# A change to a kernel

A Trainium2 kernel in raw Bass. Each change is traced through the code before it is run; then its result is given, and at the end why.

## The inputs

From the reference program:

~~~python
D_MODEL = 1024
BATCH = 1
SEQ = 256
DEPTH = 2
DEC_BATCH = 8
DEC_SEQ = 4
PAST_LEN = 2048
PAGE_SIZE = 128
CHUNK = 128
A_GROUPS = 8
A_GROUP_DIM = 128
D_A = A_GROUPS * A_GROUP_DIM
D_B = D_MODEL
CONV_W = 31
N_MEM = 256
M_HEADS = 4
M_HEAD_DIM = 256
D_M = M_HEADS * M_HEAD_DIM
PEER_HEADS = 8
PEER_KEY_DIM = 128
PEER_HALF = PEER_KEY_DIM // 2
N_KEYS = 128
N_EXPERTS = N_KEYS * N_KEYS
PEER_TOPK = 16
PEER_BLOCK = 256
EPS = 1e-6
SPLITS = [D_A, 2 * D_A, 2 * D_A + D_B, 2 * D_A + 2 * D_B, 2 * D_A + 2 * D_B + D_M,
          2 * D_A + 2 * D_B + D_M + D_MODEL, 2 * D_A + 2 * D_B + D_M + 2 * D_MODEL]
D_IN = 2 * D_A + 2 * D_B + D_M + 3 * D_MODEL
kernel_name = 'hybrid_sgu_conformer_peer_decoder_step'
_drawn_inputs = setup_inputs
def setup_inputs(seed: int = 0) -> dict:
    key = jax.random.key(seed)
    ks = iter(jax.random.split(key, 40))
    f32 = jnp.float32
    def nrm(shape, scale):
        return jax.random.normal(next(ks), shape, f32) * scale
    def gain(shape):
        return 1.0 + 0.05 * jax.random.normal(next(ks), shape, f32)
    return {
        'x_prompt': nrm((BATCH, SEQ, D_MODEL), 1.0),
        'x_sample': nrm((DEC_BATCH, DEC_SEQ, D_MODEL), 1.0),
        'mem_prompt': nrm((BATCH, N_MEM, D_MODEL), 1.0),
        'cache_mem_k': nrm((DEPTH, DEC_BATCH, N_MEM, M_HEADS, M_HEAD_DIM), 1.0),
        'cache_mem_v': nrm((DEPTH, DEC_BATCH, N_MEM, M_HEADS, M_HEAD_DIM), 1.0),
        'state_conv': nrm((DEPTH, DEC_BATCH, CONV_W - 1, D_B), 0.5),
        'norm_mix_g': gain((DEPTH, D_MODEL)),
        'w_in': nrm((DEPTH, D_MODEL, D_IN), D_MODEL ** -0.5),
        'a_ln_g': gain((DEPTH, D_A)),
        'a_ln_b': nrm((DEPTH, D_A), 0.02),
        'a_ws': nrm((DEPTH, A_GROUPS, CHUNK, CHUNK), 0.5 * CHUNK ** -0.5),
        'a_bs': gain((DEPTH, A_GROUPS, CHUNK)),
        'b_conv_w': nrm((DEPTH, CONV_W, D_B), CONV_W ** -0.5),
        'b_conv_b': nrm((DEPTH, D_B), 0.02),
        'b_ln_g': gain((DEPTH, D_B)),
        'b_ln_b': nrm((DEPTH, D_B), 0.02),
        'mem_norm_g': gain((DEPTH, D_MODEL)),
        'w_mem_k': nrm((DEPTH, D_MODEL, D_M), D_MODEL ** -0.5),
        'w_mem_v': nrm((DEPTH, D_MODEL, D_M), D_MODEL ** -0.5),
        'w_o_a': nrm((DEPTH, D_A, D_MODEL), D_A ** -0.5),
        'w_o_b': nrm((DEPTH, D_B, D_MODEL), D_B ** -0.5),
        'w_o_m': nrm((DEPTH, D_M, D_MODEL), D_M ** -0.5),
        'w_out': nrm((DEPTH, D_MODEL, D_MODEL), 0.5 * D_MODEL ** -0.5),
        'norm_ffn_g': gain((DEPTH, D_MODEL)),
        'peer_wq': nrm((DEPTH, D_MODEL, PEER_HEADS * PEER_KEY_DIM), D_MODEL ** -0.5),
        'peer_keys': nrm((DEPTH, PEER_HEADS, 2, N_KEYS, PEER_HALF), PEER_HALF ** -0.5),
        'peer_u': nrm((DEPTH, N_EXPERTS, D_MODEL), D_MODEL ** -0.5),
        'peer_v': nrm((DEPTH, N_EXPERTS, D_MODEL), (PEER_HEADS * PEER_TOPK) ** -0.5),
        'final_norm_g': gain((D_MODEL,)),
    }
def setup_inputs(seed=0):
    import zlib
    import numpy as np
    out = dict(_drawn_inputs(seed))
    spreads = {}
    factors = {'a_ln_b': 2.787,
     'a_bs': 4.172,
     'b_conv_b': 4.812,
     'b_ln_g': 3.731,
     'b_ln_b': 8.0,
     'norm_ffn_g': 3.812}
    for name, (base, spread) in spreads.items():
        noise = np.random.default_rng([zlib.crc32(name.encode()), seed]).standard_normal(out[name].shape)
        drawn = base * np.exp(spread * noise) if base else spread * noise
        out[name] = __import__('jax').numpy.asarray(drawn.astype(out[name].dtype))
    for name, factor in factors.items():
        out[name] = (out[name] * factor).astype(out[name].dtype)
    return out
~~~

## The kernel

This version passes the check below. Parts that the changes do not touch are left out, as marked.

~~~python
from contextlib import ExitStack
import numpy as np
import concourse.bass as bass
from concourse import mybir
F32 = mybir.dt.float32
U32 = mybir.dt.uint32
ALU = mybir.AluOpType
ACT = mybir.ActivationFunctionType
AX = mybir.AxisListType
P = 128
DEPTH = 2
D = 1024
# ... lines 13 to 15 left out
TILES = 3
# ... lines 17 to 20 left out
EPS = 1e-6
PH, NK, TOPK = 8, 128, 16
NEXP = NK * NK
NEG = -3.0e38
PORTIONS = 2 * DEPTH
COLS = (P, P + T_S)
TB = ((0,), (1, 2))
GROUPS = (4, 5)
STEPS = (8, 10)
FIRST = [sum(STEPS[i % 2] for i in range(m)) for m in range(PORTIONS + 1)]
NSTEP = FIRST[PORTIONS]
PAIRS = 8
SLOTS = 5
SCORE_SLOTS = 10
GROUP = []
# ... lines 36 to 71 left out
RUN = ("ids", "cmax", "gexp", "scaled", "dots", "gel", "diag", "v_used", "xrep", "xadd")
# ... lines 73 to 80 left out
def parts(p):
# ... lines 82 to 91 left out
    out = [("rows", 4), ("tr", 6)] + some("glu", h, *range(8))
# ... lines 93 to 116 left out
LEAD, TAIL = 2, 10
DENSE = ("glu", "mk", "mv", "q", "O", "va", "ua", "sg", "mg", "out")
TURN = []
# ... lines 120 to 122 left out
def emptied(m, name):
    last = TURN[m % 2][name][1]
    kind, i = last.rstrip("0123456789"), int(last[len(last.rstrip("0123456789")):])
    of, k = {"glu": ("glu", i + 1), "mk": ("kt", i + 1), "mv": ("vm", i + 1), "q": ("q", i + 1), "va": ("va", i + 1),
             "ua": ("ua", i + 1), "sg": ("ya", i + 1), "mg": ("mg", i + 1), "out": ("xo", i + 1), "O": ("o", i + 1)}[kind]
    return of, at(of, m, k)
def reach(m, u):
    last = PAIRS * STEPS[(m - 1) % 2] - TAIL
    place = PLACE[m % 2]
    if u >= last:
        return place.get(f"sc{u - last + 1}", 1e9)
    if m == 1:
        return place["glu1"] + (place["sc1"] - place["glu1"]) * (u + 1) / (last + 1)
    return place["sc1"] * (u - LEAD) / (last - LEAD)
# ... lines 137 to 142 left out
def build(nc, x_in, consts_in, mem_in, cache_in, state_in, w_in, small_in, vecs_in, fing_in, ws_in, wss_in,
          keys_in, uv_in, y_out, memk_out, memv_out, convp_out, convs_out, vn_out):
    with ExitStack() as ctx:
        def sb(name, shape, dt=F32):
            return ctx.enter_context(nc.sbuf_tensor(name, shape, dt))
        def sem(name):
            return ctx.enter_context(nc.semaphore(name))
        S = {name: sem("s_" + name) for name in tuple(PER) + RUN}
        w_landed = [sem(f"w_landed{i}") for i in range(RING)]
        uv_landed = [sem(f"uv_landed{i}") for i in range(SLOTS)]
        x_landed = [sem(f"x_landed{t}") for t in range(TILES)]
        early_landed = [sem(f"early_landed{i}") for i in range(len(EARLY))]
        consts_landed, small_landed = sem("consts_landed"), sem("small_landed")
        mem_landed, state_landed, ws_landed = sem("mem_landed"), sem("state_landed"), sem("ws_landed")
        k_stored, v_stored, k_landed, v_landed = sem("k_stored"), sem("v_stored"), sem("k_landed"), sem("v_landed")
# ... lines 158 to 163 stand in the diff
        ring = [ring_region[:, 2 * D * i:2 * D * (i + 1)] for i in range(RING)]
        x = sb("x", [P, TILES, D])
        consts = sb("consts", [P, 2 * P + 32 + 16])
        ident, ones = consts[:, 0:P], consts[:, P:2 * P]
        fold = consts[:, 2 * P:2 * P + 32]
        iota16 = consts[:, 2 * P + 32:2 * P + 48]
        small = sb("small", [P, KB * CONV_W + 5 * KB])
        wconv = small[:, 0:KB * CONV_W].rearrange("p (c w) -> p c w", c=KB)
        g_mix, g_mem, conv_b, bln_g, bln_b = (small[:, KB * (CONV_W + i):KB * (CONV_W + i + 1)] for i in range(5))
        vecs = sb("vecs", [P, P])
        BS, LN_G, LN_B, FFN_G = (slice(32 * i, 32 * i + KB) for i in range(4))
        def feature(name):
            return sb(name, [P, KB, COLS[1]])
# ... lines 177 to 181 left out
        y_rows_buf = [yMA[:, :, :].rearrange("p c t -> p (c t)")[:, 0:D], yB[:, :, :].rearrange("p c t -> p (c t)")[:, 0:D],
                      merged_flat[0:T_S, 0:D]]
        rb_mem = merged_flat[:, 0:M]
        ext_p = sb("ext_p", [P, KB, PAST + P])
        ext_s_flat = sb("ext_s", [P, KB * NSEQ * (PAST + DSEQ)])[:, :]
# ... lines 187 to 191 left out
        sg = sb("sg", [P, 2, COLS[1]])
        rb = sb("rb", [P, COLS[1]])
        taps_s = merged_flat[:, 0:T_S * CONV_W].rearrange("p (n t w) -> p n t w", n=NSEQ, t=DSEQ)
        phase = sb("phase", [P, 4 * D])
        xrep = [sb(f"xrep{i}", [P, D]) for i in range(2)]
        xr_own = [phase[:, 0:D], phase[0:T_S, D:2 * D]]
        xr_first = [xrep[1][:, :], xrep[0][0:T_S, :]]
        kT = phase[:, 0:2 * D].rearrange("p (c t) -> p c t", c=KB)
        vmem = phase[:, 2 * D:4 * D].rearrange("p (m d) -> p m d", m=2)
        vn = [phase[:, 0:D], phase[0:T_S, D:2 * D]]
        wsT = phase[:, 2 * D:3 * D].rearrange("p (g t) -> p g t", g=KB)
        wsS = phase[0:T_S, 3 * D:3 * D + KB * T_S].rearrange("p (g t) -> p g t", g=KB)
        csq = phase[:, 0:KB * COLS[1]].rearrange("p (c t) -> p c t", c=KB)
        pqT = phase[:, 0:KB * COLS[1]].rearrange("p (c t) -> p c t", c=KB)
        xnf_s = phase[0:T_S, KB * COLS[1]:KB * COLS[1] + D]
        fing = phase[:, 0:D]
        xnf_p = sb("xnf", [P, D])
        xnf = [xnf_p[:, :], xnf_s]
        scores = sb("scores", [P, SCORE_SLOTS, 256])
        pick = sb("pick", [P, 512 + 244])
# ... lines 212 to 215 left out
            return pick[:, taken[0] - n:taken[0]]
        top_v, top_if, cand_v, ab_f = cut(32), cut(32), cut(16), cut(32)
        pick_k = ab_f
        eid_f, gexp, gate, hid, gel = cut(16), cut(16), cut(32), cut(32), cut(32)
        gsum, grec, ncmax = cut(1), cut(1), cut(1)
        diag = sb("diag", [P, 4, 2, 32])
        gated_fold = sb("gated_fold", [P, 2 * PAIRS, 32])
        stat = sb("stat", [P, 60])
        ssq, msq, rt, rstd = (stat[:, 3 * i:3 * i + 3] for i in range(4))
        rsum, rmax, nmax, rinv = (stat[:, 12 + 2 * i:14 + 2 * i] for i in range(4))
# ... lines 226 to 231 stand in the diff
        top_i = idx_u[:, 32:64]
        cand_i = idx_u[:, 64:80]
        ab_u = idx_u[:, 80:112]
        bank = [ctx.enter_context(nc.psum_tensor(f"bank{i}", [P, 512], F32)) for i in range(8)]
        vbank, turn, s_bank, t_bank = bank[0:2], bank[2:5], bank[5:7], bank[7]
        def score_bank(m, k):
            return (t_bank, turn[1] if m else vbank[1]) if k % 2 else s_bank
        block = ctx.enter_context(nc.Block())
        ROWS = (P, T_S)
        def landed(m, kind, i):
            if (m, kind, i) in EARLY:
                return early_landed[i], 16
# ... lines 244 to 249 left out
        def buf(m, kind, i):
            if (m, kind, i) in EARLY:
                return uvbuf[6 + i]
            return ring[ITEM[m, kind, i] % RING]
        @block.sync
        def _(sp):
# ... lines 256 to 274 left out
            for m in range(PORTIONS):
                l, p = m // 2, m % 2
                rows_l = slice(P * l, P * (l + 1))
# ... lines 278 to 284 left out
                for n, it in enumerate(items(m)):
# ... lines 286 to 295 left out
                    if p == 1 and n == 8:
# ... lines 297 to 299 left out
                        sp.dma_start(phase[:, 0:2 * D], memk_out[rows_l, :]).then_inc(k_landed, 16)
# ... lines 301 to 307 left out
                    if p == 0 and (kind, i) == ("mv", 2):
                        sp.wait_ge(S["kt"], at("kt", m, 4))
                        sp.dma_start(memk_out[rows_l, :], phase[:, 0:2 * D]).then_inc(k_stored, 16)
                    if p == 0 and (kind, i) == ("va", 3):
                        sp.wait_ge(S["vm"], at("vm", m, 4))
                        sp.dma_start(memv_out[rows_l, :], phase[:, 2 * D:4 * D]).then_inc(v_stored, 16)
                    if m == 0 and (kind, i) == ("mv", 0):
                        for _, _, c in EARLY:
                            r = WROW["glu", c]
                            sp.dma_start(uvbuf[6 + c], w_in[P * r:P * (r + 1), :]).then_inc(early_landed[c], 16)
                    if p == 0 and (kind, i) == ("out", 0):
                        sp.wait_ge(S["pe_sgu"], at("pe_sgu", m + 1, 0))
                        sp.dma_start(phase[:, 2 * D:4 * D], memv_out[rows_l, :]).then_inc(v_landed, 16)
# ... lines 321 to 323 left out
                        sp.dma_start(wsT, ws_in[rows_l, :].rearrange("p (g t) -> p g t", g=KB)).then_inc(ws_landed, 16)
                        if p:
                            sp.dma_start(wsS, wss_in[T_S * l:T_S * (l + 1), :].rearrange("p (g t) -> p g t", g=KB)).then_inc(ws_landed, 16)
                    if p and (kind, i) == ("ua", 1):
                        sp.wait_ge(S["ln_done"], at("ln_done", m, 2))
                        sp.dma_start(vn_out[T_S * l:T_S * (l + 1), :], vn[1]).then_inc(vn_stored, 16)
            sp.wait_ge(S["pe_sc"], at("pe_sc", PORTIONS, 0))
            sp.dma_start(fing, fing_in).then_inc(fing_landed, 16)
            sp.wait_ge(y_rows, 1)
            sp.dma_start(y_out[:, 0:D], y_rows_buf[0]).then_inc(y_stored, 16)
            sp.wait_ge(y_rows, 2)
# ... lines 335 to 348 stand in the diff
                s, k, b = t // PAIRS, t % PAIRS, t % SLOTS
                pool.wait_ge(S["ids"], s + 1)
                if t in (3, 4):
# ... lines 352 to 357 stand in the diff
                        out=uvbuf[2 * b + i], out_offset=None, in_=uv_in,
                        in_offset=bass.IndirectOffsetOnAxis(ap=ids[:, c:c + 1], axis=0),
                    ).then_inc(uv_landed[b], 16)
            def mixing(m):
                l, p = m // 2, m % 2
                place = PLACE[p]
                yield place["tr"]
                if m:
                    pool.wait_ge(S["conv"], at("conv", m, 0))
                if p == 0:
# ... lines 368 to 389 left out
            first = stepper(mixing(1))
            first(PLACE[1]["tr"])
            for t in range(SLOTS):
                gather(t)
            for m in range(PORTIONS):
                mix = first if m == 0 else stepper(mixing(m + 1)) if m + 1 < PORTIONS else None
                for u in range(PAIRS * STEPS[m % 2]):
                    t = PAIRS * FIRST[m] + u
                    if t + SLOTS < PAIRS * NSTEP:
                        gather(t + SLOTS)
# ... lines 400 to 402 left out
        def _(act):
            def A(out, in_, func, name, bias=0.0, scale=1.0, accum=None):
                ins = nc.scalar.activation(out, in_, func, bias=bias, scale=scale, **({} if accum is None else {"accum_out": accum}))
                return ins.then_inc(S[name], 1)
            def norm_rows(m):
                if m >= 2:
                    act.wait_ge(S["pe_sc"], at("pe_sc", m, 0))
                for i, t in enumerate(TB[m % 2]):
                    r = ROWS[i]
                    act.wait_ge(x_landed[t], 16)
                    if m >= 2:
                        act.wait_ge(S["xadd"], sum(GROUPS[j % 2] for j in range(m - 1)))
                    A((xr_first if m == 1 else xr_own)[i], x[0:r, t], ACT.Square, "sq", accum=ssq[0:r, t:t + 1])
                for i, t in enumerate(TB[m % 2]):
                    r = ROWS[i]
                    act.wait_ge(S["ms"], at("ms", m, i + 1))
                    A(rt[0:r, t:t + 1], msq[0:r, t:t + 1], ACT.Sqrt, "rt")
            def mixing(m):
                l, p = m // 2, m % 2
                place, nt, tiles = PLACE[p], COLS[p], TB[p]
                yield place["rows"]
                if m != 1:
                    norm_rows(m)
                for c in range(KB):
# ... lines 427 to 433 left out
                    if p == 0 and c == 1:
                        act.wait_ge(mem_landed, 16 * (l + 1))
                        act.wait_ge(S["pe_xt"], at("pe_xt", m, 2))
                        A(kT, memT, ACT.Square, "memsq")
                    if p == 0 and c == 3:
                        act.wait_ge(S["memvar"], at("memvar", m, 1))
                        A(rb_mem, rb_mem, ACT.Sqrt, "rt_mem")
# ... lines 441 to 605 left out
                for i, t in enumerate(tiles):
                    r = ROWS[i]
                    act.wait_ge(S["ms_f"], at("ms_f", m, i + 1))
                    A(rt[0:r, t:t + 1], msq[0:r, t:t + 1], ACT.Sqrt, "rt_f")
# ... lines 610 to 633 left out
            def repeat_rows(gg, i):
                m, t, _, r0 = GROUP[gg]
                if i == 0:
                    act.wait_ge(S["xfrow"], at("xfrow", m + 1, 0))
                    if gg == 0:
                        act.wait_ge(S["pe_xt"], at("pe_xt", 1, 3))
                    if gg >= 2:
                        act.wait_ge(S["dots"], 2 * PAIRS * (gg - 1))
                ins = nc.scalar.activation(xrep[gg % 2][32 * i:32 * (i + 1), :], xnf[1 if t == 2 else 0][r0:r0 + 32], ACT.Copy)
# ... lines 643 to 647 left out
            def diags(t):
                s, k = t // PAIRS, t % PAIRS
                act.wait_ge(S["gel"], t + 1)
                act.wait_ge(S["scaled"], 2 * s + k // 4 + 1)
                if t >= 4:
                    act.wait_ge(S["v_used"], t - 3)
                for i in range(2):
                    c = 2 * k + i
                    ins = nc.scalar.activation(diag[:, t % 4, i], gated_fold[:, c], ACT.Copy, scale=gel[:, 16 * (s % 2) + c:16 * (s % 2) + c + 1])
                ins.then_inc(S["diag"], 1)
            before = sum(GROUPS[i % 2] for i in range(PORTIONS - 1))
            def final(t, rows, groups):
                act.wait_ge(S["pe_sc"], at("pe_sc", PORTIONS, 0))
                act.wait_ge(S["xadd"], groups)
                nc.scalar.activation(y_rows_buf[t][rows], x[rows, t], ACT.Square, accum_out=ssq[rows, t:t + 1]).then_inc(sq_y, 1)
            def final_root(t, rows, j):
                act.wait_ge(ms_y, j + 1)
                nc.scalar.activation(rt[rows, t:t + 1], msq[rows, t:t + 1], ACT.Sqrt).then_inc(rt_y, 1)
            act.wait_ge(one_set, 1)
            nc.scalar.activation(root_one, one, ACT.Sqrt)
# ... lines 668 to 671 left out
            first = stepper(mixing(1))
            for m in range(PORTIONS):
                mix = first if m == 0 else stepper(mixing(m + 1)) if m + 1 < PORTIONS else None
                for u in range(PAIRS * STEPS[m % 2]):
                    t = PAIRS * FIRST[m] + u
                    s, k = t // PAIRS, t % PAIRS
# ... lines 678 to 681 left out
                    if k == 2 and s + 1 < NSTEP:
                        gate_exp(s + 1)
                    if s % 2 == 0 and k >= 4 and s // 2 + 1 < len(GROUP):
                        repeat_rows(s // 2 + 1, k - 4)
                    if mix:
                        mix(reach(m + 1, u - 1))
                    if m == PORTIONS - 1 and u == 20:
                        final(0, slice(0, P), before)
                        final_root(0, slice(0, P), 0)
                    if m == PORTIONS - 1 and u == 24:
                        final(2, slice(0, T_S), before + 1)
                        final_root(2, slice(0, T_S), 1)
                    if m == PORTIONS - 1 and u == 70:
# ... lines 695 to 702 stand in the diff
            def norm_rows(m):
                for i, t in enumerate(TB[m % 2]):
                    r = ROWS[i]
                    dve.wait_ge(S["sq"], at("sq", m, i + 1))
                    V.tensor_scalar(msq[0:r, t:t + 1], ssq[0:r, t:t + 1], 1.0 / D, EPS, ALU.mult, ALU.add).then_inc(S["ms"], 1)
                for i, t in enumerate(TB[m % 2]):
                    r = ROWS[i]
                    dve.wait_ge(S["rt"], at("rt", m, i + 1))
                    V.reciprocal(rstd[0:r, t:t + 1], rt[0:r, t:t + 1])
                    dve.drain()
                    V.tensor_scalar((xr_first if m == 1 else xr_own)[i], x[0:r, t], rstd[0:r, t:t + 1], None, ALU.mult).then_inc(S["xrow"], 1)
            def mixing(m):
                l, p = m // 2, m % 2
                place, nt, tiles = PLACE[p], COLS[p], TB[p]
                def convolve(c0, taps):
                    for w in taps:
                        dve.drain()
                        for c in range(c0, c0 + 4):
                            if w == 0:
                                V.tensor_scalar(yB[:, c, 0:P], ext_p[:, c, 0:P], wconv[:, c, 0:1], conv_b[:, c:c + 1], ALU.mult, ALU.add)
                            else:
                                ins = V.scalar_tensor_tensor(out=yB[:, c, 0:P], in0=ext_p[:, c, w:w + P], scalar=wconv[:, c, w:w + 1],
                                                             in1=yB[:, c, 0:P], op0=ALU.mult, op1=ALU.add)
                            if w == CONV_W - 1 and c == KB - 1:
                                ins.then_inc(S["conv"], 1)
                def sample_taps(c):
                    dve.drain()
                    for t in range(DSEQ):
                        V.tensor_tensor(taps_s[:, :, t], ext_s[:, c, :, t:t + CONV_W],
                                        wconv[:, c].unsqueeze(1).to_broadcast([P, NSEQ, CONV_W]), ALU.mult)
                    dve.drain()
                    V.tensor_reduce(yB[:, c, P:P + T_S], taps_s[:, :, :, :].rearrange("p n t w -> p (n t) w"), AX.X, ALU.add)
# ... lines 735 to 740 left out
                yield place["rows"]
# ... lines 742 to 745 left out
                for i in range(2):
                    dve.wait_ge(S["pe_xt"], at("pe_xt", m, i + 1))
                    V.tensor_tensor(xnT[:, 4 * i:4 * i + 4, 0:P], turn[i][:, :].rearrange("p (k t) -> p k t", k=4),
                                    g_mix[:, 4 * i:4 * i + 4].unsqueeze(2).to_broadcast([P, 4, P]), ALU.mult).then_inc(S["xnt"], 1)
                if p:
                    dve.wait_ge(S["pe_xt"], at("pe_xt", m, 3))
                    V.tensor_tensor(xnT[:, :, P:P + T_S], turn[2][:, 0:256].rearrange("p (k t) -> p k t", k=8),
                                    g_mix.unsqueeze(2).to_broadcast([P, KB, T_S]), ALU.mult).then_inc(S["xnt"], 1)
                for c in range(KB):
# ... lines 755 to 766 left out
                    ins = V.tensor_tensor(ext_p[:, c, PAST:], val[:, 0:P], sg[:, c % 2, 0:P], ALU.mult)
                    if p:
                        ins = V.tensor_tensor(ext_s[:, c, :, PAST:], val[:, P:nt].rearrange("p (n t) -> p n t", n=NSEQ),
                                              sg[:, c % 2, P:nt].rearrange("p (n t) -> p n t", n=NSEQ), ALU.mult)
                    ins.then_inc(S["glu"], 1)
                    if p == 0 and c == 2:
                        dve.wait_ge(S["pe_memsq"], at("pe_memsq", m, 1))
                        V.tensor_scalar(rb_mem, s_bank[0][:, 0:M], 1.0 / D, EPS, ALU.mult, ALU.add).then_inc(S["memvar"], 1)
                    if p == 0 and c == 4:
                        dve.wait_ge(S["rt_mem"], at("rt_mem", m, 1))
                        V.reciprocal(rb_mem, rb_mem)
                        dve.drain()
                        for k in range(KB):
                            V.scalar_tensor_tensor(out=memT[:, k], in0=memT[:, k], scalar=g_mem[:, k:k + 1], in1=rb_mem,
                                                   op0=ALU.mult, op1=ALU.mult).then_inc(S["memn"], 1)
                def att_max(h):
# ... lines 783 to 785 left out
                    V.tensor_reduce(rmax[:, j:j + 1], s_bank[j][:, 0:M], AX.X, ALU.max)
                    dve.drain()
                    V.tensor_scalar(nmax[:, j:j + 1], rmax[:, j:j + 1], -HD ** -0.5, None, ALU.mult).then_inc(S["nm"], 1)
                def att_norm(h):
# ... lines 790 to 792 left out
                    dve.drain()
                    V.tensor_scalar(prob[j], prob[j], rinv[:, j:j + 1], None, ALU.mult).then_inc(S["p"], 1)
# ... lines 795 to 797 left out
                def max_sample(j):
                    dve.wait_ge(S["pe_sk"], at("pe_sk", m, 4 * j + 4))
                    V.tensor_reduce(rmax[:, j:j + 1], s_bank[j][:, 0:M], AX.X, ALU.max)
                    dve.drain()
                    V.tensor_scalar(nmax[:, j:j + 1], rmax[:, j:j + 1], -HD ** -0.5, None, ALU.mult).then_inc(S["nm_s"], 1)
                def norm_sample(j):
                    dve.wait_ge(S["pexp_s"], at("pexp_s", m, j + 1))
                    V.reciprocal(rinv[:, j:j + 1], rsum[:, j:j + 1])
                    dve.drain()
                    V.tensor_scalar(prob[j], prob[j], rinv[:, j:j + 1], None, ALU.mult).then_inc(S["p_s"], 1)
# ... lines 808 to 832 left out
                else:
                    yield place["q0"]
                    sample_taps(KB - 1)
                    dve.drain()
                    ys = yB[:, :, P:nt]
                    V.tensor_tensor(ys, ys, conv_b.unsqueeze(2).to_broadcast([P, KB, T_S]), ALU.add).then_inc(S["conv_s"], 1)
# ... lines 839 to 865 left out
                for t in range(1 + p):
# ... lines 867 to 870 left out
                    dve.drain()
                    V.bn_aggr(mv[0:r, t], bnst[0:r, :])
                    dve.drain()
# ... lines 874 to 884 left out
                def gated(first, last, taps):
                    for c in range(first, last):
# ... lines 887 to 892 left out
                        if c < KB:
                            V.scalar_tensor_tensor(out=out, in0=gate_c, scalar=1.0, in1=own, op0=ALU.add, op1=ALU.mult).then_inc(S["mg"], 1)
                        else:
                            V.scalar_tensor_tensor(out=gate_c, in0=gate_c, scalar=1.0, in1=own, op0=ALU.add, op1=ALU.mult)
                            dve.drain()
                            V.tensor_tensor(out, out, gate_c, ALU.add).then_inc(S["mg"], 1)
# ... lines 899 to 925 left out
                for i in range(4):
# ... lines 927 to 933 left out
                    V.tensor_tensor(u, u, two(dense(m, f"sg{i}"), nt), ALU.mult).then_inc(S["ya"], 1)
# ... lines 935 to 938 left out
                V.scalar_tensor_tensor(out=yB[:, :, 0:nt], in0=s_bank[0][:, 0:nt].unsqueeze(1).to_broadcast([P, KB, nt]), scalar=-1.0 / D,
                                       in1=yB[:, :, 0:nt], op0=ALU.mult, op1=ALU.add).then_inc(S["cd"], 1)
# ... lines 941 to 943 left out
                V.tensor_scalar(rb[:, 0:nt], t_bank[:, 0:nt], 1.0 / D, EPS, ALU.mult, ALU.add).then_inc(S["cvar"], 1)
                dve.wait_ge(S["rt_c"], at("rt_c", m, 1))
                V.reciprocal(rb[:, 0:nt], rb[:, 0:nt])
                dve.drain()
                V.tensor_tensor(yB[:, :, 0:nt], yB[:, :, 0:nt], rb[:, 0:nt].unsqueeze(1).to_broadcast([P, KB, nt]), ALU.mult).then_inc(S["cn"], 1)
# ... lines 949 to 952 left out
                for i in range(4):
# ... lines 954 to 956 left out
                    ins = V.scalar_tensor_tensor(out=xs, in0=got[:, 0:256], scalar=0.5, in1=xs, op0=ALU.mult, op1=ALU.add)
                    if p:
                        for g in range(4):
                            xs = x[0:T_S, 2, 256 * i + 64 * g:256 * i + 64 * (g + 1)]
                            ins = V.scalar_tensor_tensor(out=xs, in0=got[32 * g:32 * (g + 1), 256:320], scalar=0.5, in1=xs,
                                                         op0=ALU.mult, op1=ALU.add)
                    ins.then_inc(S["xo"], 1)
                for i, t in enumerate(tiles):
                    r = ROWS[i]
                    dve.wait_ge(S["sq_f"], at("sq_f", m, i + 1))
                    V.tensor_scalar(msq[0:r, t:t + 1], ssq[0:r, t:t + 1], 1.0 / D, EPS, ALU.mult, ALU.add).then_inc(S["ms_f"], 1)
                dve.wait_ge(S["pe_ffn"], at("pe_ffn", m, 1))
                for i, t in enumerate(tiles):
                    r = ROWS[i]
                    dve.wait_ge(S["rt_f"], at("rt_f", m, i + 1))
                    V.reciprocal(rstd[0:r, t:t + 1], rt[0:r, t:t + 1])
                    dve.drain()
                    for n in range(2):
                        ins = V.scalar_tensor_tensor(out=halves(xnf[i], n), in0=halves(x[0:r, t], n), scalar=rstd[0:r, t:t + 1],
                                                     in1=s_bank[n][0:r, :], op0=ALU.mult, op1=ALU.mult)
# ... lines 977 to 979 left out
            def top16(vals, idx, src, scratch):
                V.max(vals[:, 0:8], src)
                dve.drain()
                V.max_index(idx[:, 0:8], vals[:, 0:8], src)
                V.match_replace(scratch, vals[:, 0:8], src, NEG)
                dve.drain()
                V.max(vals[:, 8:16], scratch)
                dve.drain()
                V.max_index(idx[:, 8:16], vals[:, 8:16], scratch)
            def pick_half(s, half):
                if half == 0:
                    m = next(i for i in range(PORTIONS) if s < FIRST[i + 1])
                    dve.wait_ge(S["score"], at("score", m, s - FIRST[m] + 1))
                    dve.drain()
                top16(top_v[:, 16 * half:16 * half + 16], top_i[:, 16 * half:16 * half + 16],
                      scores[:, s % SCORE_SLOTS, NK * half:NK * (half + 1)], rest[:, NK * half:NK * (half + 1)])
            def pick_pairs():
                dve.drain()
                V.tensor_tensor(cand.rearrange("p (a b) -> p a b", a=16), top_v[:, 0:16].unsqueeze(2).to_broadcast([P, 16, 16]),
                                top_v[:, 16:32].unsqueeze(1).to_broadcast([P, 16, 16]), ALU.add)
                V.tensor_copy(top_if, top_i)
                dve.drain()
                top16(cand_v, cand_i, cand, rest)
                dve.drain()
                V.tensor_scalar(ncmax, cand_v[:, 0:1], -1.0, None, ALU.mult).then_inc(S["cmax"], 1)
            def pick_experts(s, l):
                V.tensor_scalar(ab_u[:, 0:16], cand_i, 4, None, ALU.logical_shift_right)
                V.tensor_scalar(ab_u[:, 16:32], cand_i, 15, None, ALU.bitwise_and)
                dve.drain()
                V.tensor_copy(ab_f, ab_u)
                dve.drain()
                oh3 = onehot.rearrange("p (k a) -> p k a", a=16)
                V.tensor_tensor(oh3, ab_f.unsqueeze(2).to_broadcast([P, 32, 16]),
                                iota16.unsqueeze(1).to_broadcast([P, 32, 16]), ALU.is_equal)
                dve.drain()
                for half in range(2):
                    part = oh3[:, 16 * half:16 * half + 16]
                    V.tensor_tensor(part, part, top_if[:, 16 * half:16 * half + 16].unsqueeze(1).to_broadcast([P, 16, 16]), ALU.mult)
                dve.drain()
                V.tensor_reduce(pick_k, oh3, AX.X, ALU.add)
                dve.drain()
                V.scalar_tensor_tensor(out=eid_f, in0=pick_k[:, 0:16], scalar=float(NK), in1=pick_k[:, 16:32], op0=ALU.mult, op1=ALU.add)
                dve.drain()
                V.tensor_scalar(ids[:, 16 * (s % 2):16 * (s % 2) + 16], eid_f, float(NEXP * l), None, ALU.add).then_inc(S["ids"], 1)
            def gates(s):
                dve.wait_ge(S["gexp"], s + 1)
                V.reciprocal(grec, gsum)
                dve.drain()
                V.tensor_scalar(gate[:, 16 * (s % 2):16 * (s % 2) + 16], gexp, grec, None, ALU.mult)
                dve.drain()
            def dots(t):
                s, k, b = t // PAIRS, t % PAIRS, t % SLOTS
# ... lines 1032 to 1038 stand in the diff
                    ins = V.tensor_tensor_reduce(out=u, in0=u, in1=xrep[gg % 2][:, :], scale=1.0, scalar=0.0,
                                                 op0=ALU.mult, op1=ALU.add, accum_out=hid[:, c:c + 1])
                ins.then_inc(S["dots"], 1)
            def scale_fold(s, half):
                c = 16 * (s % 2) + 8 * half
                if s:
                    dve.wait_ge(S["diag"], PAIRS * (s - 1) + 4 * half + 4)
                V.tensor_tensor(gated_fold[:, 8 * half:8 * half + 8], fold.unsqueeze(1).to_broadcast([P, 8, 32]),
                                gate[:, c:c + 8].unsqueeze(2).to_broadcast([P, 8, 32]), ALU.mult).then_inc(S["scaled"], 1)
            def add_group(gg):
                m, t, _, r0 = GROUP[gg]
                dve.wait_ge(S["v_used"], 2 * PAIRS * (gg + 1))
                for i in range(2):
                    if i:
                        dve.drain()
                    for n in range(2):
                        xs = x[r0:r0 + 32, t, 512 * n:512 * (n + 1)]
                        ins = V.tensor_tensor(xs, xs, vbank[gg % 2][32 * (2 * i + n):32 * (2 * i + n + 1), :], ALU.add)
                ins.then_inc(S["xadd"], 1)
            def final(t, rows, j):
                dve.wait_ge(sq_y, j + 1)
                V.tensor_scalar(msq[rows, t:t + 1], ssq[rows, t:t + 1], 1.0 / D, EPS, ALU.mult, ALU.add).then_inc(ms_y, 1)
                dve.wait_ge(rt_y, j + 1)
                V.reciprocal(rstd[rows, t:t + 1], rt[rows, t:t + 1])
                dve.drain()
                dve.wait_ge(fing_landed, 16)
                for n in range(2):
# ... lines 1066 to 1073 stand in the diff
            dve.wait_ge(consts_landed, 16)
            stepper(mixing(0))(1e9)
            pick_half(0, 0)
            pick_half(0, 1)
            pick_pairs()
            pick_experts(0, 0)
            first = stepper(mixing(1))
            first(PLACE[1]["tr"])
            gates(0)
            scale_fold(0, 0)
            scale_fold(0, 1)
            pick_half(1, 0)
            pick_half(1, 1)
            for m in range(PORTIONS):
                mix = first if m == 0 else stepper(mixing(m + 1)) if m + 1 < PORTIONS else None
                for u in range(PAIRS * STEPS[m % 2]):
                    t = PAIRS * FIRST[m] + u
                    s, k = t // PAIRS, t % PAIRS
                    dots(t)
                    if k == 0 and s + 1 < NSTEP:
                        pick_pairs()
                    elif k == 1 and s + 1 < NSTEP:
                        pick_experts(s + 1, layer(s + 1))
                    elif k == 3 and s + 1 < NSTEP:
                        gates(s + 1)
                    elif k == 5 and s + 1 < NSTEP:
                        scale_fold(s + 1, 0)
                    elif k == 6 and s + 2 < NSTEP:
                        pick_half(s + 2, 0)
                    elif k == 7 and s + 2 < NSTEP:
                        pick_half(s + 2, 1)
                    elif mix:
                        mix(reach(m + 1, u - 1))
                    if k == 1 and s:
                        scale_fold(s, 1)
                    if k == 2 and s % 2 == 0 and s:
                        add_group(s // 2 - 1)
                    if mix:
                        mix(reach(m + 1, u - 1))
                    if m == PORTIONS - 1 and u == 20:
                        final(0, slice(0, P), 0)
                    if m == PORTIONS - 1 and u == 24:
# ... lines 1116 to 1123 stand in the diff
            def weights(m, kind, i):
                pe.wait_ge(*landed(m, kind, i))
                return buf(m, kind, i).rearrange("p (k c) -> p k c", k=KB)
            def down(out, w, b, rhs):
                for k in range(KB):
                    ins = MM(out, w[:, k, P * b:P * (b + 1)], rhs(k), start=k == 0, stop=k == KB - 1)
                return ins
            def across(out, lhs, w):
                for k in range(KB):
                    ins = MM(out, lhs(k), w[:, k, :], start=k == 0, stop=k == KB - 1)
                return ins
            def across_sample(out, lhs, w):
                for k in range(KB):
                    for g in range(4):
                        ins = MM(out[32 * g:32 * (g + 1), 256:320], lhs(k), w[:, k, 64 * g:64 * (g + 1)], start=k == 0, stop=k == KB - 1)
                return ins
            def transposes(rows, rows_s, name, m, ready):
                p = m % 2
                for i in range(2):
                    pe.wait_ge(S[ready], at(ready, m, 1 + i if ready == "xfrow" else 1))
                    for k in range(4):
                        ins = nc.tensor.transpose(turn[i][:, P * k:P * (k + 1)], rows[:, P * (4 * i + k):P * (4 * i + k + 1)], ident)
# ... lines 1146 to 1151 left out
            def mixing(m):
# ... lines 1153 to 1166 left out
                for c in range(KB):
# ... lines 1168 to 1173 left out
                    if p == 0 and c == 2:
                        pe.wait_ge(S["memsq"], at("memsq", m, 1))
                        for k in range(KB):
                            ins = MM(s_bank[0][:, 0:M], ones, kT[:, k], start=k == 0, stop=k == KB - 1)
# ... lines 1178 to 1198 left out
                def att_scores(h):
# ... lines 1200 to 1207 left out
                    for d in range(2):
                        ins = MM(s_bank[h % 2][:, 0:M], yMA[:, 2 * h + d, 0:P], kT[:, 2 * h + d], start=d == 0, stop=d == 1)
# ... lines 1210 to 1378 left out
                def spatial(i):
# ... lines 1380 to 1384 left out
                    for b in range(2):
# ... lines 1386 to 1390 left out
                        if p:
                            MM(out[:, a + P:a + nt], vn[1][:, ch], wsS[:, g], start=True, stop=False)
                            ins = MM(out[:, a + P:a + nt].rearrange("p (n t) -> p n t", n=NSEQ), row_g,
                                     vecs[BS, 0:DSEQ].unsqueeze(1).to_broadcast([KB, NSEQ, DSEQ]), start=False, stop=True)
# ... lines 1395 to 1412 left out
                for k in range(KB):
                    ins = MM(s_bank[0][:, 0:nt], ones, yB[:, k, 0:nt], start=k == 0, stop=k == KB - 1)
# ... lines 1415 to 1418 left out
                for k in range(KB):
                    ins = MM(t_bank[:, 0:nt], ones, csq[:, k, 0:nt], start=k == 0, stop=k == KB - 1)
# ... lines 1421 to 1444 left out
                def score(k):
# ... lines 1446 to 1452 left out
                    a = GROUP[(FIRST[m] + k) // 2][2]
                    for i in range(4):
                        h = 4 * (k % 2) + i
                        for b in range(2):
                            part = slice(64 * b, 64 * (b + 1))
                            ins = MM(score_bank(m, k)[b][32 * i:32 * (i + 1), 0:NK], pqT[part, h, a:a + 32], keys[part, h],
# ... lines 1459 to 1472 left out
                if m == 0:
                    pe.wait_ge(S["pq"], at("pq", m, 4))
                    transposes(*xr_first, "pe_xt", 1, "xrow")
                for k in range(1, STEPS[p]):
                    yield from score(k)
            def values(t):
                s, k, b = t // PAIRS, t % PAIRS, t % SLOTS
                gg = s // 2
                first, last = s % 2 == 0 and k == 0, s % 2 == 1 and k == PAIRS - 1
                if first and gg >= 2:
# ... lines 1483 to 1488 stand in the diff
                        ins = MM(vbank[gg % 2][c:c + 32, :], diag[:, t % 4, i], uvbuf[2 * b + i][:, D + 512 * n:D + 512 * (n + 1)],
                                 start=first, stop=last)
                ins.then_inc(S["v_used"], 1)
            pe.wait_ge(consts_landed, 16)
            stepper(mixing(0))(1e9)
            first = stepper(mixing(1))
            first(PLACE[1]["glu2"])
            for m in range(PORTIONS):
                mix = first if m == 0 else stepper(mixing(m + 1)) if m + 1 < PORTIONS else None
                for u in range(PAIRS * STEPS[m % 2]):
# ... lines 1499 to 1504 stand in the diff
    I = {k: np.asarray(v) for k, v in inputs.items()}
    L = DEPTH
    def cols(w):
        return w.reshape(KB, P, -1).transpose(1, 0, 2)
    xs = I["x_sample"].reshape(T_S, D)
    x_rows = np.stack([I["x_prompt"][0, :P], I["x_prompt"][0, P:], np.concatenate([xs] * 4)], axis=1)
    consts = np.concatenate([np.eye(P), np.ones((P, P)), np.tile(np.eye(32), (4, 1)), np.tile(np.arange(16), (P, 1))], axis=1).astype(np.float32)
    memT = cols(np.ascontiguousarray(I["mem_prompt"][0].T)).reshape(P, -1)
    ck = I["cache_mem_k"].reshape(L, NSEQ, M, HEADS, 2, P).transpose(0, 1, 5, 3, 4, 2).reshape(L, NSEQ, P, -1)
    cv = I["cache_mem_v"].reshape(L, NSEQ, 2, P, D).transpose(0, 1, 3, 2, 4).reshape(L, NSEQ, P, -1)
    cache = np.concatenate([ck, cv], axis=1)
    st = I["state_conv"].reshape(L, NSEQ, PAST, KB, P).transpose(0, 4, 3, 1, 2)
    state = np.concatenate([st, np.zeros(st.shape[:-1] + (DSEQ,), st.dtype)], axis=-1)
    wl = []
    for l in range(L):
        w = cols(I["w_in"][l])
        part = [w[:, :, D * i:D * (i + 1)] for i in range(8)]
        def blocks(a, b):
            return [np.concatenate([a[:, :, P * c:P * (c + 1)], b[:, :, P * c:P * (c + 1)]], axis=2) for c in range(KB)]
# ... lines 1524 to 1526 left out
        tiles += quarters(cols(I["w_mem_k"][l])) + quarters(cols(I["w_mem_v"][l])) + quarters(part[4]) + quarters(part[1]) + quarters(part[0])
        for g, name in ((part[7], "w_o_m"), (part[5], "w_o_a"), (part[6], "w_o_b")):
            tiles += blocks(g, cols(I[name][l]))
        tiles += quarters(cols(I["w_out"][l])) + quarters(cols(I["peer_wq"][l]))
# ... lines 1531 to 1535 left out
    small = np.concatenate([wc] + [chan(I[n]) for n in ("norm_mix_g", "mem_norm_g", "b_conv_b", "b_ln_g", "b_ln_b")], axis=2)
    vecs = np.stack([I["a_bs"], *(I[n].reshape(L, KB, P) for n in ("a_ln_g", "a_ln_b", "norm_ffn_g"))], axis=1)
    vecs = np.concatenate([vecs, np.zeros((L, 4, 32 - KB, P), vecs.dtype)], axis=2)
    fing = np.broadcast_to(I["final_norm_g"][None], (P, D))
# ... lines 1540 to 1544 left out
    arrays = {
        "x_in": x_rows.reshape(P, TILES, D), "consts_in": consts, "mem_in": memT, "cache_in": cache.reshape(-1, 2 * D),
        "state_in": state.reshape(L * P, -1), "w_in": wall.reshape(L * NW * P, -1), "small_in": small.reshape(L * P, -1),
        "vecs_in": vecs.reshape(L * P, P), "fing_in": fing, "ws_in": ws.reshape(L * P, -1),
        "wss_in": wss.reshape(L * T_S, -1), "keys_in": keys.reshape(L * P, -1),
        "uv_in": np.concatenate([I["peer_u"], I["peer_v"]], axis=2).reshape(-1, 2 * D),
    }
    arrays = {k: np.ascontiguousarray(a) for k, a in arrays.items()}
    outs = {
        "y_out": (P, 3 * D), "memk_out": (L * P, 2 * D), "memv_out": (L * P, 2 * D), "convp_out": (L * P, KB * PAST),
# ... lines 1555 to 1561 left out
    y = r["y_out"].reshape(P, TILES, D)
# ... lines 1563 to 1570 left out
~~~

## The check

Each version is built for the chip and then run in the instruction-level simulator with its race detector on. The run must end, and the outputs must be finite and agree with the reference within bounds. A version can fail by a data race, a semaphore race, a deadlock, NaN or inf, wrong values, a read of memory that it has not written, or a refusal by the build. The simulator fills memory that was never written with NaN and refuses most reads of bytes that still belong to an earlier tile.

## Change 1, to the kernel above

~~~diff
--- before.py
+++ after.py
@@ -158,6 +158,7 @@
         fing_landed, y_rows = sem("fing_landed"), sem("y_rows")
         conv_stored, vn_stored, y_stored = sem("conv_stored"), sem("vn_stored"), sem("y_stored")
         sq_y, ms_y, rt_y, one_set = sem("sq_y"), sem("ms_y"), sem("rt_y"), sem("one_set")
+        pe_last, u_landed = sem("pe_last"), sem("u_landed")
         uv_region = sb("uv", [P, 2 * SLOTS * 2 * D])
         uvbuf = [uv_region[:, 2 * D * i:2 * D * (i + 1)] for i in range(2 * SLOTS)]
         ring_region = sb("ring", [P, RING * 2 * D])
@@ -226,6 +227,9 @@
         mv = stat[:, 20:26].rearrange("p (t c) -> p t c", t=3)
         bnst = stat[:, 26:38]
         one, root_one = stat[:, 50:51], stat[:, 51:52]
+        x_last, fing_last, y_last, fold_last = (phase[:, 3 * D + 256 * i:3 * D + 256 * (i + 1)] for i in range(4))
+        fold_last = fold_last[:, 0:P]
+        ssq_last, msq_last, rt_last, rstd_last = (stat[:, 52 + i:53 + i] for i in range(4))
         lnv, lrt, lrs = (stat[:, 38 + 2 * i:40 + 2 * i] for i in range(3))
         idx_u = sb("idx_u", [P, 112], U32)
         ids = idx_u[:, 0:32]
@@ -335,14 +339,14 @@
             sp.dma_start(y_out[0:T_S, 2 * D:3 * D], y_rows_buf[2]).then_inc(y_stored, 16)
             sp.wait_ge(y_rows, 3)
             sp.dma_start(y_out[0:96, D:2 * D], y_rows_buf[1][0:96]).then_inc(y_stored, 16)
-            for n in range(2):
-                sp.wait_ge(y_rows, 4 + n)
-                sp.dma_start(y_out[96:P, D + 512 * n:D + 512 * (n + 1)], y_rows_buf[1][96:P, 512 * n:512 * (n + 1)]).then_inc(y_stored, 16)
+            sp.wait_ge(y_rows, 4)
+            for q in range(4):
+                sp.dma_start(y_out[96:P, D + 256 * q:D + 256 * (q + 1)], y_last[32 * q:32 * (q + 1)]).then_inc(y_stored, 16)
             sp.wait_ge(k_stored, DEPTH * 16)
             sp.wait_ge(v_stored, DEPTH * 16)
             sp.wait_ge(conv_stored, DEPTH * 32)
             sp.wait_ge(vn_stored, DEPTH * 16)
-            sp.wait_ge(y_stored, 16 * (TILES + 2))
+            sp.wait_ge(y_stored, 16 * (TILES + 4))
         @block.gpsimd
         def _(pool):
             def gather(t):
@@ -352,6 +356,15 @@
                     pool.wait_ge(S["pe_glu"], at("pe_glu", 1, 4 * (t - 2)))
                 if t >= SLOTS:
                     pool.wait_ge(S["v_used"], t - SLOTS + 1)
+                if t == PAIRS * NSTEP - 1:
+                    for half, landed_half in ((0, u_landed), (1, uv_landed[b])):
+                        for i in range(2):
+                            c = 16 * (s % 2) + 2 * k + i
+                            nc.gpsimd.indirect_dma_start(
+                                out=uvbuf[2 * b + i][:, D * half:D * (half + 1)], out_offset=None, in_=uv_in[:, D * half:D * (half + 1)],
+                                in_offset=bass.IndirectOffsetOnAxis(ap=ids[:, c:c + 1], axis=0),
+                            ).then_inc(landed_half, 16)
+                    return
                 for i in range(2):
                     c = 16 * (s % 2) + 2 * k + i
                     nc.gpsimd.indirect_dma_start(
@@ -695,8 +708,10 @@
                         final(1, slice(0, 96), before + 4)
                         final_root(1, slice(0, 96), 2)
             nc.scalar.activation(root_one, one, ACT.Sqrt)
-            final(1, slice(96, P), before + 5)
-            final_root(1, slice(96, P), 3)
+            act.wait_ge(S["xadd"], before + 5)
+            nc.scalar.activation(y_last, x_last, ACT.Square, accum_out=ssq_last).then_inc(sq_y, 1)
+            act.wait_ge(ms_y, 4)
+            nc.scalar.activation(rt_last, msq_last, ACT.Sqrt).then_inc(rt_y, 1)
         @block.vector
         def _(dve):
             V = nc.vector
@@ -1032,7 +1047,10 @@
                 gg = s // 2
                 if k == 0 and s % 2 == 0:
                     dve.wait_ge(S["xrep"], gg + 1)
-                dve.wait_ge(uv_landed[b], 32 * (t // SLOTS + 1))
+                if t == PAIRS * NSTEP - 1:
+                    dve.wait_ge(u_landed, 32)
+                else:
+                    dve.wait_ge(uv_landed[b], 32 * (t // SLOTS + 1))
                 for i in range(2):
                     c = 16 * (s % 2) + 2 * k + i
                     u = uvbuf[2 * b + i][:, 0:D]
@@ -1066,8 +1084,24 @@
                     cols = slice(512 * n, 512 * (n + 1))
                     ins = V.scalar_tensor_tensor(out=y_rows_buf[t][rows, cols], in0=x[rows, t, cols], scalar=rstd[rows, t:t + 1],
                                                  in1=fing[rows, cols], op0=ALU.mult, op1=ALU.mult)
-                    if n == 1 or j == 3:
-                        ins.then_inc(y_rows, 1)
+                ins.then_inc(y_rows, 1)
+            def last_rows():
+                for q in range(4):
+                    rows, cols = slice(32 * q, 32 * (q + 1)), slice(256 * q, 256 * (q + 1))
+                    V.tensor_copy(x_last[rows], x[96:P, 1, cols])
+                    V.tensor_copy(fing_last[rows], fing[rows, cols])
+                V.tensor_copy(fold_last.rearrange("p (a b) -> p a b", a=4), fold.unsqueeze(1).to_broadcast([P, 4, 32]))
+                dve.drain()
+            def last_norm():
+                gg = len(GROUP) - 1
+                dve.wait_ge(S["v_used"], 2 * PAIRS * (gg + 1))
+                V.tensor_tensor(x_last, x_last, vbank[gg % 2][:, 0:256], ALU.add).then_inc(S["xadd"], 1)
+                dve.wait_ge(pe_last, 1)
+                V.tensor_scalar(msq_last, s_bank[0][:, 0:1], 1.0 / D, EPS, ALU.mult, ALU.add).then_inc(ms_y, 1)
+                dve.wait_ge(rt_y, 4)
+                V.reciprocal(rstd_last, rt_last)
+                dve.drain()
+                V.scalar_tensor_tensor(out=y_last, in0=x_last, scalar=rstd_last, in1=fing_last, op0=ALU.mult, op1=ALU.mult).then_inc(y_rows, 1)
             def layer(s):
                 return next(i for i in range(PORTIONS) if s < FIRST[i + 1]) // 2
             V.memset(one, 1.0).then_inc(one_set, 1)
@@ -1116,8 +1150,8 @@
                         final(2, slice(0, T_S), 1)
                     if m == PORTIONS - 1 and u == 70:
                         final(1, slice(0, 96), 2)
-            add_group(len(GROUP) - 1)
-            final(1, slice(96, P), 3)
+                        last_rows()
+            last_norm()
         @block.tensor
         def _(pe):
             MM = nc.tensor.matmul
@@ -1483,6 +1517,14 @@
                     pe.wait_ge(S["xadd"], gg - 1)
                 pe.wait_ge(S["diag"], t + 1)
                 pe.wait_ge(uv_landed[b], 32 * (t // SLOTS + 1))
+                if gg == len(GROUP) - 1:
+                    for i in range(2):
+                        for q in range(4):
+                            c = D + 256 * q
+                            ins = MM(vbank[gg % 2][32 * q:32 * (q + 1), 0:256], diag[:, t % 4, i], uvbuf[2 * b + i][:, c:c + 256],
+                                     start=first and i == 0, stop=last and i == 1)
+                    ins.then_inc(S["v_used"], 1)
+                    return
                 for i in range(2):
                     for n in range(2):
                         c = 32 * (2 * i + n)
@@ -1499,6 +1541,8 @@
                     values(PAIRS * FIRST[m] + u)
                     if mix:
                         mix(max(reach(m + 1, u), PLACE[1]["glu3"]) if m == 0 else reach(m + 1, u))
+            pe.wait_ge(sq_y, 4)
+            MM(s_bank[0][:, 0:1], fold_last, ssq_last, start=True, stop=True).then_inc(pe_last, 1)
 def kernel(**inputs):
     import concourse.bacc as bacc
     from concourse.bass_utils import run_bass_kernel_spmd
~~~

### Trace

1. The hunks, in order:
 - Semaphores `pe_last` and `u_landed` are added.
 - New views: `x_last`, `fing_last`, `y_last` and `fold_last` in `phase[:, 3D:4D]`; four columns at 52 to 55 of `stat`.
 - SP stores rows 96:128 of tile 1 as four quarters after `y_rows` 4, and the `y_stored` total changes.
 - Pool splits the gather of the last pair into u and v halves.
 - ACT ends with Square and Sqrt on the new views.
 - DVE `dots` waits on `u_landed` for the last t.
 - `final` increments once; `last_rows` and `last_norm` are new.
 - `last_rows()` is called at u == 70, and `last_norm()` replaces the closing `add_group` and `final`.
 - PE `values` gets a quarter layout for the last group, then a folding matmul into `s_bank[0]`.

2. Constants. STEPS (8, 10) over four portions gives NSTEP = 36 and 288 pairs, so the last t is 287. GROUPS sums to 4+5+4+5 = 18, the last gg is 17, and `before` = 13. For t = 287: s = 35, k = 7, b = 2, t//5 = 57.

3. Gather counts. An ordinary t adds 32 to `uv_landed[b]`. At t = 287 half 0 adds 2×16 to `u_landed`, half 1 adds 2×16 to `uv_landed[2]`. Slot 2 serves t = 2, 7, ..., 287, which is 58 trips, so PE's wait of 32*58 is exact. DVE's wait of 32 on `u_landed` is the full total of its two DMAs. The Trainium skill's DMA page warns that an intermediate count proves nothing; no intermediate value is awaited here. Pool waits `v_used` 283 first, so `values(282)` has met its wait at 57*32 before new increments arrive. DVE's earlier wait lies behind that through gel and diag.

4. Could `dots(287)` race with the v DMA? It reads and writes `uvbuf[4..5][:, 0:D]`; the v half writes `D:2D`. The bytes are disjoint. PE reads only `D:2D` after `uv_landed`.

5. Does the half source address the right row? `in_=uv_in[:, D * half:D * (half + 1)]` keeps row pitch 2D and, for half 1, start D. The index on axis 0 must be multiplied by 2D, and the start must be honoured. How the builder forms that multiplier, and whether it takes a nonzero start, is not printed; the Trainium skill does not say. A multiplier taken from the sliced shape would be D and give wrong experts. This remains the unresolved risk.

6. The last group's matmuls. s = 34, 35. For i = 0, 1 and q = 0..3 the output is `vbank[1][32q:32q+32, 0:256]`, with lhs `diag[:, t % 4, i]` of 32 columns and rhs columns D+256q. Start holds only at t = 272 with i = 0. Could a start clear another quarter? The PSUM page puts the cleared region at bank × written quadrants, and each q is its own quadrant. i = 1 accumulates onto i = 0, so both pairs sum in one place. The opening wait `xadd` ≥ gg-1 = 16 still precedes the branch, so `add_group(15)` has released bank 1. `v_used` rises once per t, reaching 288.

7. `last_rows` at u = 70, t = 278. `add_group(16)` ran at s = 34, k = 2, which is u = 66. Finals at before+1 for tile 2 and before+4 for rows 0:96 fix the last group as tile 1, r0 = 96, which `x[96:P, 1, cols]` matches. Quarter q lands on partitions 32q. Nothing later adds to those x rows. `fing[rows, cols]` is a row broadcast, so any partitions serve; `final(1, ...)` just before it waited `fing_landed`.

8. Does anyone still hold `phase[:, 3D:4D]`? Overlapping names are `vmem`, and `wsT`/`wsS`, of which `wsS` covers 32 partitions of 3D:3D+256. `csq` and `pqT` end at 1280, `xnf_s` at 2304, below 3072. The readers belong to portion 3's mixing, which DVE itself completed, waiting on PE's later results and then on scores. SP's ws loads are consumed by PE before those results. The memv reload is likewise behind PE's use. `fing` lies at 0:D. No open access remains at u = 70.

9. `stat` has 60 columns; printed views end at 52 and the new ones take 52:56. They overlap nothing printed, and there is no allocation growth.

10. Tail by hand. DVE waits `v_used` 288, adds `vbank[1][:, 0:256]` to `x_last`, with one PSUM input, and makes `xadd` 18. ACT waits before+5 = 18, squares into `y_last`, and makes `sq_y` 4 after finals' 1, 2, 3. PE waits 4 and folds. DVE waits `pe_last`, writes `msq_last`, `ms_y` 4. ACT's Sqrt gives `rt_y` 4. DVE finishes `y_last`, `y_rows` 4. No wait points backwards, and PE reaches its last wait after `values(287)`.

11. Are the PE operands ordered? `fold_last` was written by DVE and drained before the `xadd` increment, which ACT awaited before `sq_y`. `ssq_last` is the accumulator of the instruction incrementing `sq_y`. Row k of `fold_last` has a one where column mod 32 equals k mod 32, so output m sums the four quarters of its row. The output is one fp32 column in bank 5 with start set. That bank's score users precede the last picks and are long finished.

12. Does ACT's junk Square in `y_last` collide with DVE's final write? DVE waits `pe_last` and `rt_y` 4, both behind that Square. `y_last` inputs all start at partition 0. Copies from partition 96 to 32q have one tensor input, so the two-input quadrant rule is not touched.

13. Stores. `y_rows` goes 1, 2, 3 from `final` and 4 at the end. SP issues 3 + 4 = 7 y stores, and 16*(3+4) matches. Quarter q goes to y_out columns D+256q, rows 96:128, as placed in step 7. Could DVE overwrite what a store reads? Nothing writes after it.

14. Weighing. The riskiest on-chip access is the reuse of `phase[:, 3D:4D]`, closed by portion 3's completed mixing ahead of `last_rows()`. Counts, quadrants and the fold agree. The one open point is the sliced indirect source of step 5, where a refusal or wrong rows cannot be shown from the printed lines. The forecast is a pass, with that reservation.

Verdict before the run: it passes the check (chance of passing: 66 in 100).

### Result

The version was refused by the build.

~~~text
AssertionError: indirect_dma_start: the indexed AP [[2048, 32768], [1, 1024]] (in_ when in_offset is given, out when out_offset is given) must be contiguous. The chip reads each indexed row at base + index * (product of the sizes after the offset axis) and ignores the AP's strides. Index a contiguous view instead, for example flatten the tensor and multiply the indices by the real row stride.
  line 1604, in kernel: build(nc, **args)
  line 350, in build: @block.gpsimd
  line 412, in _: gather(t + SLOTS)
  line 363, in gather: nc.gpsimd.indirect_dma_start(
~~~

## Trying a fix

Step 5 found it: the indexed `in_=uv_in[:, D * half:D * (half + 1)]` has row stride 2048 but row size 1024. A repair can supply a contiguous view of 1024-wide rows and indices 2*id + half; DVE can compute them before it signals `ids`.

~~~diff
--- before.py
+++ after.py
@@ -360,8 +360,9 @@
                     for half, landed_half in ((0, u_landed), (1, uv_landed[b])):
                         for i in range(2):
-                            c = 16 * (s % 2) + 2 * k + i
+                            c = 2 * half + i
                             nc.gpsimd.indirect_dma_start(
-                                out=uvbuf[2 * b + i][:, D * half:D * (half + 1)], out_offset=None, in_=uv_in[:, D * half:D * (half + 1)],
-                                in_offset=bass.IndirectOffsetOnAxis(ap=ids[:, c:c + 1], axis=0),
+                                out=uvbuf[2 * b + i][:, D * half:D * (half + 1)], out_offset=None,
+                                in_=uv_in[:, :].rearrange("e (h d) -> (e h) d", h=2),
+                                in_offset=bass.IndirectOffsetOnAxis(ap=top_i[:, c:c + 1], axis=0),
                             ).then_inc(landed_half, 16)
                     return
@@ -1036,4 +1037,7 @@
                 V.scalar_tensor_tensor(out=eid_f, in0=pick_k[:, 0:16], scalar=float(NK), in1=pick_k[:, 16:32], op0=ALU.mult, op1=ALU.add)
                 dve.drain()
+                if s == NSTEP - 1:
+                    for half in range(2):
+                        V.tensor_scalar(top_i[:, 2 * half:2 * half + 2], eid_f[:, 14:16], 2.0, float(2 * NEXP * l + half), ALU.mult, ALU.add)
                 V.tensor_scalar(ids[:, 16 * (s % 2):16 * (s % 2) + 16], eid_f, float(NEXP * l), None, ALU.add).then_inc(S["ids"], 1)
             def gates(s):
~~~

The flattened view has 65536 contiguous rows of 1024, and the largest index, 65535, is exact in fp32. `top_i` is free: step 35 is the last pick, `pick_pairs` has copied it and drains follow. Pool waits for `ids` 36, raised after the new writes on DVE. No space or semaphore is added. The remaining risks are the builder's handling of the flattened view and a fault in the tail that the refusal hid; a pass is likely. Chance of passing: 80 in 100.

The patched version passed the check.

The run confirms that the build accepts the flattened view and that the outputs agree; the patched version was not run on a chip. The patch cures the fault for the check: the last gather now reads the half-rows it named, and the separate u and v landings stay. It adds no wait and gives up nothing of the change. `cand_i`, likewise unused after the last pick, could also hold the four indices.

## Why change 1 failed

The message gives the deciding rule: an indexed row starts at base + index * (product of the sizes after the offset axis), and the AP's strides are ignored. Hence the indexed AP must be contiguous. Before the change `gather` passed `uv_in` whole, so that product and the row pitch were the same 2D, and the plain expert ids in `ids` found their rows.

On a chip. The build refuses this version, so no program exists and nothing reaches a chip.

The trace in hindsight. Step 5 reached the place and named the danger, "A multiplier taken from the sliced shape would be D and give wrong experts", and then left it open. Step 14 passed over it with "a refusal or wrong rows cannot be shown from the printed lines". A pass was thus assumed for a new kind of operand whose addressing had not been settled.

The printed code showed the contrast: the existing gather indexes `uv_in` whole, and the new one is the only printed indexed source whose row size differs from its pitch. Whoever knows that the row step is the product of the sizes gets wrong row addresses from these lines; that the build refuses such an AP is stated only by the message. The nonzero start of half 1 was a side question: the pitch mismatch is there in either half.

The counts in steps 2, 3, 7, 10 and 13 hold on a recount. They concern loop constants, group rows, semaphores and stores, and have no bearing on the refusal. Step 8 wrongly lists `wsT` among the names that overlap the new views: it is `phase[:, 2 * D:3 * D]` and ends where `x_last` begins. That slip has no bearing on the refusal either.

To carry over. When a change gives an indirect DMA another view to index, as source or destination, see that the view is contiguous. For a slice of columns indexed by row, compare the row pitch with the product of the sizes after the offset axis. If they differ, the indexed AP is not contiguous and this build refuses it; a flattened view needs its indices rescaled to match.
